# A change to a kernel

A Trainium2 kernel in Tile. Each change is traced through the code before it is run; then its result is given, and at the end why.

## The inputs

From the reference program:

~~~python
D_MODEL = 1024
BATCH = 1
SEQ = 1024
DEPTH = 1
DEC_BATCH = 8
DEC_SEQ = 4
PAST_LEN = 8192
PAGE_SIZE = 128
D_MIX = 2 * D_MODEL
POOL_WIDTH = D_MIX // 4
POOL_WINDOWS = (2, 4, 8, 16)
POOL_GROUPS = len(POOL_WINDOWS)
POOL_GDIM = POOL_WIDTH // POOL_GROUPS
POOL_BUF = max(POOL_WINDOWS) - 1
SSD_WIDTH = D_MIX // 2
SSD_HEAD_DIM = 64
SSD_HEADS = SSD_WIDTH // SSD_HEAD_DIM
SSD_GROUPS = 2
SSD_HPG = SSD_HEADS // SSD_GROUPS
SSD_STATE = 128
SSD_CHUNK = 128
SSD_GN = SSD_GROUPS * SSD_STATE
SSD_CONV_DIM = SSD_WIDTH + 2 * SSD_GN
CONV_WIDTH = 4
LRU_WIDTH = D_MIX // 4
LRU_HEADS = 8
LRU_HDIM = LRU_WIDTH // LRU_HEADS
LRU_C = 8.0
N_MEM = 256
MEM_HEADS = 4
MEM_HDIM = D_MODEL // MEM_HEADS
D_FF = -(-8 * D_MODEL // (3 * 256)) * 256
EPS = 1e-6
OFF_POOL = 0
OFF_Z = OFF_POOL + POOL_WIDTH
OFF_XBC = OFF_Z + SSD_WIDTH
OFF_DT = OFF_XBC + SSD_CONV_DIM
OFF_GATE = OFF_DT + SSD_HEADS
OFF_LRU = OFF_GATE + LRU_WIDTH
N_IN = OFF_LRU + LRU_WIDTH
F32 = jnp.float32
~~~

The reference program's inputs, by name, type and shape:

~~~text
x_prompt: float32 [1, 1024, 1024]
x_sample: float32 [8, 4, 1024]
mem_prompt: float32 [1, 256, 1024]
state_pool: float32 [1, 8, 15, 512]
state_ssd_conv: float32 [1, 8, 3, 1536]
state_ssd: float32 [1, 8, 16, 64, 128]
state_lru_conv: float32 [1, 8, 3, 512]
state_lru: float32 [1, 8, 512]
cache_mem_k: float32 [1, 8, 256, 4, 256]
cache_mem_v: float32 [1, 8, 256, 4, 256]
norm_mix: float32 [1, 1024]
w_in: float32 [1, 1024, 4112]
pool_w: float32 [1, 4, 128, 128]
pool_scale: float32 [1, 512]
ssd_conv_w: float32 [1, 4, 1536]
ssd_conv_b: float32 [1, 1536]
ssd_dt_bias: float32 [1, 16]
ssd_a_log: float32 [1, 16]
ssd_d: float32 [1, 16]
ssd_norm: float32 [1, 1024]
lru_conv_w: float32 [1, 4, 512]
lru_conv_b: float32 [1, 512]
lru_wa: float32 [1, 8, 64, 64]
lru_ba: float32 [1, 8, 64]
lru_wx: float32 [1, 8, 64, 64]
lru_bx: float32 [1, 8, 64]
lru_lambda: float32 [1, 512]
w_out: float32 [1, 2048, 1024]
norm_mem: float32 [1, 1024]
w_mem_q: float32 [1, 1024, 1024]
w_mem_k: float32 [1, 1024, 1024]
w_mem_v: float32 [1, 1024, 1024]
w_mem_o: float32 [1, 1024, 1024]
norm_ffn: float32 [1, 1024]
w_ffn_gate: float32 [1, 1024, 2816]
w_ffn_up: float32 [1, 1024, 2816]
w_ffn_down: float32 [1, 2816, 1024]
norm_final: float32 [1024]
~~~

## The kernel

This version passes the check below. Parts that the changes do not touch are left out, as marked.

~~~python
import heapq
import itertools
from contextlib import ExitStack
import concourse.bass as bass
import concourse.tile as tile
from concourse import mybir
from concourse._compat import with_exitstack
F32 = mybir.dt.float32
F32R = mybir.dt.float32r
AF = mybir.ActivationFunctionType
OP = mybir.AluOpType
PSUM = bass.MemoryType.PSUM
P = 128
SEQ, NB, NS = 1024, 8, 4
ST = NB * NS
T = SEQ + ST
CW = 352
NCH = 3
LASTP = SEQ - 2 * CW
DM = 1024
KD = DM // P
FF = 2816
FT = FF // P
NG, GK = 3, 3
F0 = NG * GK * 2
NB8 = ("B11", "B12", "B21", "B22", "T1", "T2", "T3", "T4")
LAST = ((0, 384), (384, 768), (768, T))
POOL_WINDOWS = (2, 4, 8, 16)
EPS = 1e-6
NCK = SEQ // P
CY = 15 + CW
TH = T // 2
HB = TH // 2
def _offsets():
    widths = dict(conv=16 * 5, pscale=4, gmix=8, gmem=8, gffn=8, gfin=8, gssd=8, dskip=8, alog=16, dtb=16,
                  lba=4, lbx=4, lam=4, lh0=32, sconv=288, lconv=96, icnt=64)
    out, at = {}, 0
    for k, w in widths.items():
        out[k] = (at, at + w)
        at += w
    return out, at
COFF, NCONST = _offsets()
MOFF = dict(tri=(0, 128), ident=(128, 256), tris=(256, 352), blk=(352, 448), bsel=(448, 456))
NMASK = 456
# ... lines 45 to 48 left out
NSMALL = _at
@with_exitstack
def hybrid_step(ctx, tc, xT, memT, consts_d, masks_d, wbd_d, poolw_d, spool_d, w_kv, w_xbc, w_dt, w_lg, w_pool, w_z, h0_d,
# ... lines 52 to 54 left out
    ctx.enter_context(tc.manual_schedule(engines={mybir.EngineType.PE, mybir.EngineType.SP}))
    cp = ctx.enter_context(tc.tile_pool(name="cp", bufs=1))
    wp = ctx.enter_context(tc.tile_pool(name="wp", bufs=2))
    sl = ctx.enter_context(tc.tile_pool(name="sl", bufs=28))
    ps_ = ExitStack()
    ps = ps_.enter_context(tc.tile_pool(name="ps", bufs=4, space=PSUM))
    dr = ctx.enter_context(tc.tile_pool(name="dr", bufs=1, space=bass.MemoryType.DRAM))
    cnt = [0]
    sm_bufs = 5
    def nm(s):
        cnt[0] += 1
        return f"{s}{cnt[0]}"
    def slot(dt=F32, name="s"):
        return sl.tile([P, T], dt, tag="slot", name=nm(name))
    now, queue = [0], []
    def spawn(gen):
        step(gen)
    def step(gen):
        n = next(gen, None)
        if n is not None:
            heapq.heappush(queue, (now[0] + n, next(order), gen))
    def tick():
        now[0] += 1
        while queue and queue[0][0] <= now[0]:
            step(heapq.heappop(queue)[2])
    def drain():
        while queue:
            tick()
    order = itertools.count()
    def mmps():
        return ps.tile([P, CW], F32, tag="mm", name=nm("mm"), bufs=3)
    def smps(shape=(P, 512), name="sm"):
        return ps.tile(list(shape), F32, tag="sm", name=nm(name), bufs=sm_bufs)
    def load_split(src, n, second):
        hi = wp.tile([P, n], F32R, tag="whi", name=nm("whi"), bufs=2, padded_shape=[P, 1024])
        lo = wp.tile([P, n], F32R, tag="wlo", name=nm("wlo"), bufs=2, padded_shape=[P, 1024])
        split_into(src, n, hi, lo, second)
        return hi, lo
    def split_into(src, n, hi, lo, second=nc.vector):
        for a in range(0, n, 512):
            b = min(a + 512, n)
            raw = wp.tile([P, b - a], F32, tag="wraw", name=nm("wraw"), bufs=3, padded_shape=[P, 512])
            nc.sync.dma_start(raw, src[:, a:b])
            nc.scalar.activation(hi[:, a:b], raw, AF.Copy)
            (second if a else nc.vector).tensor_tensor(lo[:, a:b], raw, hi[:, a:b].bitcast(F32), op=OP.subtract)
    def strips():
        lists = [(w_xbc[m], DM) for m in (8, 10, 0, 1, 2, 3, 9, 11, 4, 5, 6, 7)]
        lists += [(w_pool[g], DM) for g in range(4)]
        lists += [(w_lg[4 * j + t], DM) for t in range(4) for j in range(2)]
        lists += [(w_z[m], DM) for m in range(8)]
        mixers = len(lists)
        lists += [(w_out2[m], DM) for m in range(8)] + [(w_out1[m], DM) for m in range(8)]
        lists += [(w_q[m], DM) for m in range(8)]
        lists += [(w_o[0, m], 512) for m in range(8)]
        yield from one_ahead(lists, mixers)
    def one_ahead(lists, mixers=0):
        ahead = None
        for i, (s, n) in enumerate(lists):
            w, ahead = ahead, load_split(s, n, nc.gpsimd if i < mixers else nc.vector)
            if w is not None:
                yield w
        yield ahead
    weights = strips()
    def unit(out, w, xs, cols, kk):
        whi, wlo = w
        for k in range(kk):
            a, b = k * P, k * P + P
            xh, xl = xs[k]
            nc.tensor.matmul(out, whi[:, a:b], xh[:, cols], start=k == 0, stop=False)
            nc.tensor.matmul(out, whi[:, a:b], xl[:, cols], start=False, stop=False)
            nc.tensor.matmul(out, wlo[:, a:b], xh[:, cols], start=False, stop=k == kk - 1)
            if k == kk // 2 - 1:
                tick()
        tick()
    def ch(c):
        return slice(c * CW, (c + 1) * CW)
    cst = cp.tile([P, NCONST], F32, name="cst")
    msk = cp.tile([P, NMASK], F32, name="msk")
    ones = cp.tile([P, P], F32, name="ones")
    nc.vector.memset(ones, 1.0)
    def cc(name, i=None, n=1):
        a, b = COFF[name]
        return cst[:, a:b] if i is None else cst[:, a + i:a + i + n]
    def mk(name):
        a, b = MOFF[name]
        return msk[:, a:b]
# ... lines 141 to 143 left out
    sp = ctx.enter_context(tc.tile_pool(name="sp", bufs=2))
    def newton(r, v, q):
        nc.scalar.activation(q, v, AF.Sqrt)
        nc.vector.reciprocal(r, q)
        nc.vector.tensor_tensor(q, r, r, op=OP.mult)
        nc.vector.tensor_tensor(q, q, v, op=OP.mult)
        nc.vector.tensor_scalar(q, q, -0.5, 1.5, op0=OP.mult, op1=OP.add)
        nc.vector.tensor_tensor(r, r, q, op=OP.mult)
    ready = [True] * NCH
    def rstd(c, acc, rbc, n0=0, n1=2):
# ... lines 154 to 159 left out
        v = sp.tile([P, 3], F32, tag="nv", name=nm("nv"))
        r = sp.tile([P, 3], F32, tag="nr", name=nm("nr"))
        q = sp.tile([P, 3], F32, tag="nq", name=nm("nq"))
# ... lines 163 to 172 left out
    def scaled(c, fn):
        while not ready[c]:
            yield 1
        fn()
    def square_into(acc, src, first, tmp, eng=nc.gpsimd):
        if first:
            nc.scalar.activation(acc, src, AF.Square)
        else:
            nc.scalar.activation(tmp, src, AF.Square)
            eng.tensor_tensor(acc, acc, tmp, op=OP.add)
    def upair(hi, lo, src, gname, m, cols):
        nc.scalar.activation(hi[:, cols], src, AF.Copy, scale=cc(gname, m))
        nc.vector.scalar_tensor_tensor(lo[:, cols], src, cc(gname, m), hi[:, cols].bitcast(F32), op0=OP.mult, op1=OP.subtract)
    ya_dram = dr.tile([P, 8, T], F32, name="ya_dram")
    acs_dram = dr.tile([P, P], F32, name="acs_dram")
    h_dram = dr.tile([P, 8, T], F32, name="h_dram")
    hid_dram = dr.tile([P, FT // 2, 8, TH], F32, name="hid_dram")
    mx_ = ExitStack()
    tp = mx_.enter_context(tc.tile_pool(name="tp", bufs=2))
    sd = mx_.enter_context(tc.tile_pool(name="sd", bufs=1))
    outs = sd.tile([P, NSMALL], F32, name="outs")
    def so(name):
        a, b = SOFF[name]
        return outs[:, a:b]
    def token_rstd(acc, r, v, q):
        pv = smps(name="pv")
        for t in range(9):
            n = min(P, T - t * P)
            nc.tensor.matmul(pv[:n, t:t + 1], acc[:, t * P:t * P + n], ones[:, :1], start=True, stop=True)
        nc.gpsimd.memset(v, 1.0)
        nc.vector.tensor_scalar(v[:, :8], pv[:, :8], 1.0 / DM, EPS, op0=OP.mult, op1=OP.add)
        nc.vector.tensor_scalar(v[:ST, 8:], pv[:ST, 8:9], 1.0 / DM, EPS, op0=OP.mult, op1=OP.add)
        newton(r, v, q)
    kv_order = ExitStack()
    kv_order.enter_context(tc.manual_schedule(engines={mybir.EngineType.Activation, mybir.EngineType.DVE}))
# ... lines 208 to 210 left out
    raws = [slot(name="kvw")[:, :DM] for _ in range(6)]
    kvw = {}
    def issue(i, a=0, b=DM):
        nc.sync.dma_start(raws[i % 6][:, a:b], w_kv[i][:, a:b])
    def split(i, part=(0, DM)):
        if part[0] == 0:
            kvw[i] = slot(F32R, "kvh")[:, :DM], slot(F32R, "kvl")[:, :DM]
        b = slice(*part)
        hi, lo = (t[:, b] for t in kvw[i])
        nc.scalar.activation(hi, raws[i % 6][:, b], AF.Copy)
        nc.vector.tensor_tensor(lo, raws[i % 6][:, b], hi.bitcast(F32), op=OP.subtract)
    mem3 = memT.rearrange("(k p) m -> p k m", p=P)
    def load_mem(j, a, b):
        nc.sync.dma_start(mr[j][:, a:b], mem3[:, 4 * j + a:4 * j + b, :])
    def split_mem(j, a, b):
        for k in range(a, b, 2):
            e = min(k + 2, b)
            nc.scalar.activation(mhi[j][:, k:e], mr[j][:, k:e], AF.Copy)
            nc.vector.tensor_tensor(mlo[j][:, k:e], mr[j][:, k:e], mhi[j][:, k:e].bitcast(F32), op=OP.subtract)
# ... lines 230 to 250 left out
    def rstd_all():
        yield 0
        t9 = tp.tile([P, 27], F32, tag="cy", name="t9", bufs=5, padded_shape=[P, CY])
# ... lines 254 to 263 left out
    def norm_x(c):
        if c == 0:
            u.extend((slot(F32R, "uh"), slot(F32R, "ul")) for _ in range(KD))
        for k in range(KD):
            x, (hi, lo) = xs[k][:, ch(c)], u[k]
            nc.vector.scalar_tensor_tensor(x, x, cc("gmix", k), rb0[:, ch(c)], op0=OP.mult, op1=OP.mult)
            nc.scalar.activation(hi[:, ch(c)], x, AF.Copy)
            (nc.gpsimd if k % 2 else nc.vector).tensor_tensor(lo[:, ch(c)], x, hi[:, ch(c)].bitcast(F32), op=OP.subtract)
    def beside(i):
        if 0 <= i - 1 < KD:
            x = slot(name="x")
            nc.sync.dma_start(x, xT[(i - 1) * P:(i - 1 + 1) * P, :])
            xs.append(x)
        if i + 5 < 16:
            issue(i + 5)
        if i + 1 < 16:
            split(i + 1)
        k = i - 1 - 2
        if 0 <= k < KD:
            square_into(acc, xs[k], k == 0, slot(name="sq") if k else None, nc.vector if k > 4 else nc.gpsimd)
        if k == KD - 1 + 2:
            spawn(rstd_all())
    for m in range(8):
        beside(m)
        pk = ps.tile([P, 256], F32, tag="mm", name=nm("pk"), bufs=3)
        unit(pk, kvw[m], mpairs, slice(0, 256), KD)
        kt = tp.tile([P, 256], F32, tag="cy", name=nm("kt"), bufs=5, padded_shape=[P, CY])
        nc.scalar.activation(kt, pk, AF.Copy)
        nc.scalar.dma_start(ktT[m * P:(m + 1) * P, :], kt)
    wdt = tp.tile([P, KD * 16], F32, tag="cy", name="wdt", bufs=5, padded_shape=[P, CY])
# ... lines 294 to 297 left out
    pv = [ps.tile([P, 512], F32, tag="mm", name=nm("pvv"), bufs=3) for _ in range(3)] + [smps(name="pvv")]
# ... lines 299 to 304 left out
        whi, wlo = kvw[8 + k]
# ... lines 306 to 318 left out
    for i in range(2):
        for j in range(2):
            vn = sd.tile([P, 512], F32, tag="seg", name=nm("vn"), bufs=4)
# ... lines 322 to 328 left out
    def softplus(p, x, n):
        tt = lambda tag: tp.tile([P, n], F32, tag=tag, name=nm("sp"), bufs=1, padded_shape=[P, CY])
# ... lines 331 to 345 left out
    dA = sd.tile([P, 144], F32, name="dA")
    acs = sd.tile([P, 144], F32, name="acs")
    dst = sd.tile([P, 144], F32, name="dst")
    eacs = sd.tile([P, 144], F32, name="eacs")
    cd = sd.tile([P, 256], F32, name="cd")
    dt = sd.tile([P, 144], F32, name="dt")
    m4 = sd.tile([P, 4], F32, name="m4")
    hb = sd.tile([P, 8], F32, name="hb")
    def dt_unit(c):
        p = mmps()
        for k in range(KD):
            for j in range(2):
                nc.tensor.matmul(p, dpad3[:, k, :], u[k][j][:, ch(c)], start=k + j == 0, stop=k + j == KD)
        nc.scalar.activation(dtT[:48, ch(c)], p[:48], AF.Copy)
        if c == NCH - 1:
            spawn(time_steps())
    def time_steps():
        dts = tp.tile([48, 96], F32, tag="cy", name="dts", bufs=5, padded_shape=[P, CY])
# ... lines 364 to 369 left out
        dtx = tp.tile([P, 144], F32, tag="cy", name="dtx", bufs=5, padded_shape=[P, CY])
# ... lines 371 to 377 left out
        aneg = sd.tile([P, 16], F32, name="aneg")
# ... lines 379 to 382 left out
        dAb = tp.tile([ST, NB, 16], F32, tag="cy", name="dAb", bufs=5, padded_shape=[P, 23, 16])
# ... lines 384 to 386 left out
        spl = sd.tile([P, 4], F32, name="spl")
# ... lines 388 to 411 left out
        at = tp.tile([P, P], F32, tag="cy", name="acsT", bufs=5, padded_shape=[P, CY])
# ... lines 413 to 417 left out
    def conv_unit(c, psum, conv_i, sstate, pout, sout, prev, y):
        raw = tp.tile([P, 3 + CW], F32, tag="raw", name=nm("raw"), bufs=3)
# ... lines 420 to 429 left out
        if c == 2:
            rs = tp.tile([P, NB, 7], F32, tag="rs", name=nm("rs"), bufs=2)
# ... lines 432 to 439 left out
    def xbc_proj(tiles):
        for m in tiles:
# ... lines 442 to 444 left out
            for c in range(NCH):
# ... lines 446 to 449 left out
                y = tp.tile([P, CW], F32, tag="cy", name=nm("cy"), bufs=5, padded_shape=[P, CY])
# ... lines 451 to 456 left out
    def ssd_prompt(g):
        Bt, Ct = xbc[8 + g], xbc[10 + g]
        hs = sd.tile([P, 512], F32, tag=f"h{g}", name=nm("h"), bufs=1)
# ... lines 460 to 462 left out
        def load(c):
            segs = [sd.tile([P, 4, P], F32, tag="seg", name=nm("seg"), bufs=4) for _ in range(2)]
            for q in range(2):
                nc.sync.dma_start(segs[q], acs_dram[None, h0(c) + 4 * q:h0(c) + 4 * q + 4, :].to_broadcast([P, 4, P]))
            return segs
        def first(c, segs):
            ea = sd.tile([P, 4, P], F32, tag="ea", name=nm("ea"), bufs=1)
# ... lines 470 to 480 left out
            cbm = sd.tile([P, P], F32, tag="cbm", name=nm("cbm"), bufs=1)
            nc.vector.tensor_tensor(cbm, pcb[:, :P], tri, op=OP.mult)
            btok = sd.tile([P, P], F32, tag="btok", name=nm("btok"), bufs=1)
# ... lines 484 to 487 left out
            xdt = sd.tile([P, 512], F32, tag="xdt", name=nm("xdt"), bufs=2)
            nc.vector.tensor_tensor(r8(xdt), r8(px), bc8(dt, c), op=OP.mult)
            xdd = sd.tile([P, 512], F32, tag="xdd", name=nm("xdd"), bufs=1)
# ... lines 491 to 494 left out
        def second(c, segs, ea, xdt, xdd, btok):
            yt = sd.tile([P, 4, P], F32, tag="yt", name=nm("yt"), bufs=1)
# ... lines 497 to 528 left out
    def ssd_sample(g):
# ... lines 530 to 532 left out
        cs = sd.tile([P, ST], F32, tag="cs", name=nm("cs"), bufs=1)
        nc.scalar.activation(cs, Ct[:, tk], AF.Copy)
        rep3 = lambda t: t[:, None, tk].to_broadcast([P, 3, ST])
        ex = sd.tile([ST, 8, 64], F32, tag="hx", name=nm("ex"), bufs=1, padded_shape=[P, 8, 64])
        nc.vector.tensor_copy(ex, eacs[:ST, hsl][:, :, None].to_broadcast([ST, 8, 64]))
        r3 = [tp.tile([P, 96], F32, tag="r3", name=nm("r3"), bufs=5) for _ in range(5)]
# ... lines 539 to 546 left out
        ebc = sd.tile([P, 4, ST], F32, tag="ebc", name=nm("ebc"), bufs=1)
# ... lines 548 to 551 left out
        cbm = sd.tile([ST, ST], F32, tag="cbms", name=nm("cbms"), bufs=1)
        nc.vector.tensor_tensor(cbm, pcb[:ST, :ST], tris[:, :ST], op=OP.mult)
        b3 = sd.tile([96, P], F32R, tag="b3", name=nm("b3"), bufs=1)
# ... lines 555 to 560 left out
        xdt = sd.tile([96, 512], F32, tag=f"h{g}", name=nm("xdts"), bufs=1, padded_shape=[P, 512])
        nc.vector.tensor_tensor(r8(xdt), r8(px[:96]), bcs(dt), op=OP.mult)
        xdd = sd.tile([96, 512], F32, tag="hx", name=nm("xdds"), bufs=1, padded_shape=[P, 512])
        nc.vector.tensor_tensor(r8(xdd), r8(xdt), bcs(dst), op=OP.mult)
        x3 = sd.tile([96, 512], F32R, tag="x3", name=nm("x3"), bufs=1)
# ... lines 566 to 572 left out
        seg = sd.tile([ST, 8, ST], F32, tag="segs", name=nm("segs"), bufs=1)
# ... lines 574 to 579 left out
        ysm = sd.tile([P, 4, ST], F32, tag="ysm", name=nm("ysm"), bufs=1)
# ... lines 581 to 585 left out
        yof = sd.tile([P, 4, ST], F32, tag="yof", name=nm("yof"), bufs=1)
        tags = [f"h{g}", "hx"] + ["xdd", "yt", "ea"] * g
        ahead = len(tags) // 2
        h0s = []
        def load_state(b):
            h0s.append(sd.tile([P, 512], F32, tag=tags[b % len(tags)], name=nm("h0"), bufs=1))
            nc.sync.dma_start(h0s[-1], h0_d[b, :, g * 512:(g + 1) * 512])
        for b in range(ahead):
            load_state(b)
        for b in range(NB):
# ... lines 596 to 598 left out
            bm = sd.tile([96, P], F32R, tag="bm", name=nm("bm"), bufs=1)
# ... lines 600 to 617 left out
    def ssd():
        yield from ssd_prompt(0)
        spawn(ssd_sample(0))
        yield from ssd_prompt(1)
        yield from ssd_sample(1)
    def lru_unit(t, c, p, raw, wbd, a, s, xgs):
        xc = tp.tile([P, CW], F32, tag="cy", name=nm("xc"), bufs=5, padded_shape=[P, CY])
# ... lines 625 to 631 left out
        lt = lambda n: tp.tile([P, CW], F32, tag="l" + n, name=nm("l" + n), bufs=1, padded_shape=[P, CY])
# ... lines 633 to 640 left out
        xg = tp.tile([P, CW], F32, tag="px", name=nm("xg"), bufs=3, padded_shape=[P, CY])
# ... lines 642 to 652 left out
        tv = tp.tile([P, NB], F32, tag="tv", name=nm("tv"), bufs=2)
# ... lines 654 to 659 left out
    def gate_unit(t, c, p, s):
        gt = tp.tile([P, CW], F32, tag="cy", name=nm("gt"), bufs=5, padded_shape=[P, CY])
        nc.scalar.activation(gt, p, AF.Gelu_apprx_tanh)
        yield 4
        nc.vector.tensor_tensor(gt, s[:, ch(c)], gt, op=OP.mult)
        nc.scalar.dma_start(ya_dram[:, 4 + t, ch(c)], gt)
    def lru():
        for t in range(4):
            wbd = sd.tile([P, 2, P], F32, tag="wbd", name=nm("wbd"), bufs=2)
# ... lines 669 to 681 left out
    H = 15
    def pool_unit(g, win, c, p, raws, pw):
        n = CW if c < 2 else LASTP
        raw = tp.tile([P, H + CW], F32, tag="px", name=nm("praw"), bufs=3)
# ... lines 686 to 691 left out
        if c == 2:
            rs = tp.tile([P, NB, H + NS], F32, tag="prs", name=nm("prs"), bufs=1)
# ... lines 694 to 697 left out
        pl = tp.tile([P, CW], F32, tag="cy", name=nm("pl"), bufs=5, padded_shape=[P, CY])
        s, L, d, i, lo = raw, H + n, 1, 0, 0
        while d < win:
            o = tp.tile([P, H + CW], F32, tag=("li", "lh")[i], name=nm("pws"), bufs=1)
# ... lines 702 to 705 left out
        if c == 0:
            e = tp.tile([P, 16], F32, tag="pe", name=nm("pe"), bufs=1)
            nc.vector.tensor_tensor(e, s[:, H:H + 16], cc("icnt", g * 16, 16), op=OP.mult)
            nc.vector.tensor_tensor(pl[:, :16], e, raw[:, H:H + 16], op=OP.subtract)
        if c == 2:
            s, d, i, lo = rs, 1, 0, 0
            while d < win:
                o = tp.tile([P, NB, H + NS], F32, tag=f"psb{i}", name=nm("psb"), bufs=1)
# ... lines 714 to 720 left out
        ya = tp.tile([P, CW], F32, tag="lr", name=nm("ya"), bufs=1, padded_shape=[P, CY])
        nc.scalar.activation(ya, pp, AF.Copy, scale=cc("pscale", g))
        nc.scalar.dma_start(ya_dram[:, g, ch(c)], ya)
    def pool():
        for g, win in enumerate(POOL_WINDOWS):
            pw = sd.tile([P, P], F32, tag="wbd", name=nm("pw"), bufs=2, padded_shape=[P, 2 * P])
            nc.sync.dma_start(pw, poolw_d[:, g])
            w = next(weights)
            raws = []
            for c in range(NCH):
                p = mmps()
                unit(p, w, u, ch(c), KD)
                spawn(pool_unit(g, win, c, p, raws, pw))
    z_pairs = []
    z_acc = []
    def z_proj(ms):
        for m in ms:
            if m == 0:
                z_acc.extend(sd.tile([P, CW], F32, tag="seg", name=nm("zacc"), bufs=4, padded_shape=[P, 512]) for _ in range(NCH))
# ... lines 740 to 742 left out
            for c in range(NCH):
                p = mmps()
                unit(p, w, u, ch(c), KD)
                zt = tp.tile([P, CW], F32, tag="cy", name=nm("zt"), bufs=5, padded_shape=[P, CY])
# ... lines 747 to 749 left out
                sq = tp.tile([P, CW], F32, tag="cy", name=nm("sq"), bufs=5, padded_shape=[P, CY]) if m else None
# ... lines 751 to 768 left out
    rp = ctx.enter_context(tc.tile_pool(name="rp", bufs=1))
    rbc = rp.tile([P, T], F32, tag="rbc", name="rbc_ssd")
    bp_ = ExitStack()
    bp = bp_.enter_context(tc.tile_pool(name="bp", bufs=1))
    h = [bp.tile([P, T], F32, tag="h", name=nm("h"), bufs=8) for _ in range(8)]
# ... lines 774 to 777 left out
    def reload():
        for i in range(8):
            t = bp.tile([P, T], F32, tag="yr", name=nm("yr"), bufs=2)
            nc.sync.dma_start(t, ya_dram[:, i, :])
            hi, lo = slot(F32R, "yh"), slot(F32R, "yl")
            nc.scalar.activation(hi, t, AF.Copy)
            nc.vector.tensor_tensor(lo, t, hi.bitcast(F32), op=OP.subtract)
            ypairs.append((hi, lo))
            yield 5
    spawn(reload())
    for m in range(8):
# ... lines 789 to 791 left out
        for c in range(NCH):
            p = mmps()
            unit(p, w, z_pairs, ch(c), 8)
            def evac(m=m, c=c, p=p):
                t = bp.tile([P, CW], F32, tag="ev", name=nm("ev"), bufs=3)
                nc.vector.tensor_tensor(t, p, rbc[:, ch(c)], op=OP.mult)
                nc.gpsimd.tensor_tensor(h[m][:, ch(c)], h[m][:, ch(c)], t, op=OP.add)
# ... lines 799 to 801 left out
    def residual(m, c, p, acc, first, gname, tmp, last=True):
        hc = h[m][:, ch(c)]
        nc.vector.tensor_tensor(hc, hc, p, op=OP.add)
        if last:
            square_into(acc, hc, first, tmp)
            if gname:
                upair(*u[m], hc, gname, m, ch(c))
    acc = rp.tile([P, T], F32, tag="acc", name="acc_mem", bufs=1)
    for m in range(8):
        w = next(weights)
        for c in range(NCH):
            p = mmps()
            unit(p, w, ypairs, ch(c), 8)
            tmp = bp.tile([P, CW], F32, tag="ev", name=nm("ev"), bufs=3)
# ... lines 816 to 818 left out
    s2 = ctx.enter_context(tc.tile_pool(name="s2", bufs=1))
    slot2 = lambda dt, name: s2.tile([P, T], dt, tag="slot2", name=nm(name), bufs=5)
    with ExitStack() as at:
        ap = at.enter_context(tc.tile_pool(name="ap", bufs=1))
        o = [None] * 8
        qq = [None] * 8
        rt = ap.tile([P, 9], F32, name="rt")
        nrt = ap.tile([P, 9], F32, name="nrt")
        def score_scale():
            yield 4
            token_rstd(acc, rt, *(ap.tile([P, 9], F32, name=t) for t in ("tv", "tq")))
            nc.vector.tensor_scalar(rt, rt, 1.0 / 16, None, op0=OP.mult)
            nc.vector.tensor_scalar(nrt, rt, -1.0, None, op0=OP.mult)
        def softmax(src, rows, out, t):
            mx = sp.tile([P, 1], F32, tag="mx", name=nm("mx"), bufs=4)
            sm = sp.tile([P, 1], F32, tag="smx", name=nm("smx"), bufs=4)
            nc.vector.tensor_reduce(mx[:rows], src, axis=mybir.AxisListType.X, op=OP.max)
            nc.vector.tensor_tensor(mx[:rows], mx[:rows], nrt[:rows, t:t + 1], op=OP.mult)
            nc.scalar.activation(out, src, AF.Exp, scale=rt[:rows, t:t + 1], bias=mx[:rows], accum_out=sm[:rows])
            nc.vector.reciprocal(sm[:rows], sm[:rows])
            nc.vector.tensor_scalar(out, out, sm[:rows], None, op0=OP.mult)
        def halves(hi, lo, src, eng=nc.vector):
            nc.scalar.activation(hi, src, AF.Copy)
            eng.tensor_tensor(lo, src, hi.bitcast(F32), op=OP.subtract)
        def q_proj(ms):
            for m in ms:
                qq[m] = (slot(F32R, "qh"), slot(F32R, "ql"))
                w = next(weights)
                for c in range(NCH):
                    p = mmps()
                    unit(p, w, u, ch(c), KD)
                    halves(qq[m][0][:, ch(c)], qq[m][1][:, ch(c)], p)
        def raw_tile(src):
            t = ap.tile([P, 2, 256], F32, tag="kvraw", name=nm("kvraw"), bufs=3)
            nc.sync.dma_start(t, src)
            return t
        def cache_pairs():
            ahead = []
            for hd in range(4):
                for src in (kc_d, vc_d):
                    for b in range(NB):
                        hi = ap.tile([P, 2, 256], F32R, tag="kvhi", name=nm("kvhi"), bufs=3)
                        lo = ap.tile([P, 2, 256], F32R, tag="kvlo", name=nm("kvlo"), bufs=3)
                        halves(hi, lo, raw_tile(src[hd, b]), nc.gpsimd if b % 2 else nc.vector)
                        ahead.append((hi, lo))
                        if len(ahead) > 2:
                            yield ahead.pop(0)
            yield from ahead
        def memory_pair(src):
            t = slot2(F32R, "mem")[:, :DM].rearrange("p (s k m) -> p s k m", s=2, k=2)
            halves(t[:, 0], t[:, 1], raw_tile(src))
            return t
        diag = rp.tile([P, T], F32R, tag="rbc", name="diag")
        nc.gpsimd.memset(diag.bitcast(F32), 0.0)
        twice = ap.tile([2 * ST, ST], F32, name="twice")
# ... lines 874 to 876 left out
        def cached(name, side):
# ... lines 878 to 890 left out
            out = ap.tile([2 * ST, 256], F32, tag="cout", name=nm("cout"), bufs=1)
            nc.scalar.activation(out, pr, AF.Copy)
            return out
        def sample_head(hd):
            def queries(k, hi, lo):
                for part, src in ((hi, qq[2 * hd + k][0]), (lo, qq[2 * hd + k][1])):
                    nc.scalar.activation(part, smp(src[:, SEQ:]).bitcast(F32), AF.Copy)
# ... lines 898 to 901 left out
            pr = ap.tile([P, 256], F32, tag="prob", name=nm("probs"), bufs=4)
# ... lines 903 to 915 left out
        def load_keys():
            a = len(kps) * 256
            kps.append(memory_pair(ktT[a:a + 256, :].rearrange("(k p) m -> p k m", p=P)))
        def head(hd):
# ... lines 920 to 926 left out
            for lt in range(13):
                if lt < 8:
# ... lines 929 to 933 left out
                    prs[lt] = ap.tile([P, 256], F32, tag="prob", name=nm("prob"), bufs=4)
                    softmax(pss, P, prs[lt], lt)
                if 2 <= lt < 10:
                    i = lt - 2
                    if i % 2 == 0:
                        pts[i // 2] = ap.tile([P, 2, 2, 256], F32R, tag="pt", name=nm("pt"), bufs=2)
# ... lines 940 to 957 left out
        def opairs(g):
            r = []
            for m in range(4 * g, 4 * g + 4):
                hi, lo = slot(F32R, "oh"), slot2(F32R, "ol") if m == 4 else slot(F32R, "ol")
                for c in range(NCH):
                    nc.scalar.activation(hi[:, ch(c)], o[m][:, ch(c)], AF.Copy)
                    nc.vector.tensor_tensor(lo[:, ch(c)], o[m][:, ch(c)], hi[:, ch(c)].bitcast(F32), op=OP.subtract)
                r.append((hi, lo))
            return r
        spawn(score_scale())
        pairs = cache_pairs()
# ... lines 969 to 978 left out
        def w_o_first(op):
            for m in range(8):
                w = next(weights)
                if m < 7:
                    nc.sync.dma_start(h[m + 1], h_dram[:, m + 1, :])
                for c in range(NCH):
                    p = mmps()
                    unit(p, w, op, ch(c), 4)
                    residual(m, c, p, None, False, None, None, last=False)
# ... lines 988 to 990 left out
        rbc = rp.tile([P, T], F32, tag="rbc", name="rbc_ffn")
    fp_ = ExitStack()
    fp = fp_.enter_context(tc.tile_pool(name="fp", bufs=1, reuse_waits="tile"))
    def both(t, c):
        return t.rearrange("p (s t) -> p s t", s=2)[:, :, c * HB:(c + 1) * HB]
    def rstd2(c):
        pv = smps(name="pv")
        cuts = [(2 * s + i, s * TH + c * HB + i * P, P) for s in range(2) for i in range(2)]
        cuts += [(4 + s, s * TH + c * HB + 2 * P, HB - 2 * P) for s in range(2)]
        for i, a, n in cuts:
            nc.tensor.matmul(pv[:n, i:i + 1], acc[:, a:a + n], ones[:, :1], start=True, stop=True)
        v, r, q = (sp.tile([P, 6], F32, tag=t, name=nm(t)) for t in ("nv", "nr", "nq"))
        nc.gpsimd.memset(v, 1.0)
        nc.vector.tensor_scalar(v[:, :4], pv[:, :4], 1.0 / DM, EPS, op0=OP.mult, op1=OP.add)
        nc.vector.tensor_scalar(v[:HB - 2 * P, 4:], pv[:HB - 2 * P, 4:6], 1.0 / DM, EPS, op0=OP.mult, op1=OP.add)
        newton(r, v, q)
        yield 2
        for s in range(2):
            pb = smps(name="pb")
            a0 = s * TH + c * HB
            for i, a, n in cuts:
                if a0 <= a < a0 + HB:
                    nc.tensor.transpose(pb[:, a - a0:a - a0 + n], r[:n, i:i + 1].to_broadcast([n, P]), ident[:n, :n])
            nc.scalar.activation(rbc[:, a0:a0 + HB], pb[:, :HB], AF.Copy)
    X, UN, T4 = {}, {}, {}
    def pair(hi, lo, src):
        nc.scalar.activation(hi, src, AF.Copy)
        nc.vector.tensor_tensor(lo, src, hi.bitcast(F32), op=OP.subtract)
    def four(t):
        return t.rearrange("p (s t) -> p s t", s=4)
    def normed(c, n0, n1):
        yield n0
        yield from rstd2(c)
        for k in range(4):
            UN[k, c] = u4 = four(slot(name="un"))
            for j in range(2):
                nc.scalar.activation(u4[:, 2 * j:2 * j + 2], both(h[k + 4 * j], c), AF.Copy, scale=cc("gffn", k + 4 * j))
                (nc.gpsimd if j else nc.vector).tensor_tensor(u4[:, 2 * j:2 * j + 2], u4[:, 2 * j:2 * j + 2], both(rbc, c),
                                                              op=OP.mult)
            for j in range(2):
                x = four(slot(F32R, "x"))
                pair(x[:, :2], x[:, 2:], u4[:, 2 * j:2 * j + 2])
                for i in range(2):
                    X[f"B{j + 1}{i + 1}", k, c] = x[:, i], x[:, 2 + i]
            if n1 and k < 3:
                yield n1
    def sums(c, n1):
        T4[c] = four(slot2(F32, "t4"))
        for k in range(4):
            u4 = UN.pop((k, c))
            tt = fp.tile([P, 4, HB], F32, tag="as", name=nm("tt"), bufs=2)
            nc.vector.tensor_tensor(tt[:, 0:2], u4[:, 1::2], u4[:, 0:2], op=OP.subtract)
            nc.vector.tensor_tensor(tt[:, 2], u4[:, 3], tt[:, 0], op=OP.subtract)
            nc.vector.tensor_tensor(T4[c][:, k], u4[:, 2], tt[:, 2], op=OP.subtract)
            x = four(slot(F32R, "x"))
            pair(x[:, :2], x[:, 2:], tt[:, 0:2])
            X["T1", k, c], X["T3", k, c] = (x[:, 0], x[:, 2]), (x[:, 1], x[:, 3])
            if k % 2 == 0:
                second = four(slot(F32R, "x"))
            hi, lo = X["T2", k, c] = second[:, k % 2 * 2], second[:, k % 2 * 2 + 1]
            pair(hi, lo, tt[:, 2])
            yield n1
    def last_sums():
        for c in range(2):
            for k in range(4):
                X["T4", k, c] = X.pop(("B12", k, c))
                pair(*X["T4", k, c], T4[c][:, k])
    held = []
    def hold():
        m = len(held)
        if m % 2 == 0:
            hold.at = [(wp if m < 4 else fp).tile([P, DM], F32R, tag=t if m < 4 else "b" + t, name=nm(t), bufs=2) for t in ("whi", "wlo")]
        hi, lo = (t[:, m % 2 * 512:m % 2 * 512 + 512] for t in hold.at)
        split_into(w_o[1, m], 512, hi, lo)
        held.append((hi, lo))
    def lefts(pairs):
        raws = []
        def load(i):
            r = [fp.tile([P, DM], F32, tag="ar", name=nm("ar"), bufs=4, padded_shape=[P, T]) for _ in range(2)]
            n = pairs[i][2]
            for k in range(2):
                for t, src in zip(r, pairs[i]):
                    nc.sync.dma_start(t[:, k * n:k * n + n], src[:, k * n:k * n + n])
            raws.append(r)
        load(0)
        for i, (_, _, z) in enumerate(pairs):
            (a11, a12), (a21, a22) = [(t[:, :z], t[:, z:2 * z]) for t in raws.pop(0)]
            if i + 1 < len(pairs):
                load(i + 1)
            if i < 2:
                for srcs in ((a11, a12), (a21, a22)):
                    yield [split_left(srcs, z)]
                continue
            sa, sb = (fp.tile([P, DM], F32, tag="as", name=nm("as"), bufs=2, padded_shape=[P, T]) for _ in range(2))
            s1, s2, s3, s4 = sa[:, :z], sa[:, z:2 * z], sb[:, :z], sb[:, z:2 * z]
            nc.gpsimd.tensor_tensor(s1, a21, a22, op=OP.add)
            nc.gpsimd.tensor_tensor(s3, a11, a21, op=OP.subtract)
            nc.vector.tensor_tensor(s2, s1, a11, op=OP.subtract)
            nc.vector.tensor_tensor(s4, a12, s2, op=OP.subtract)
            for srcs in ((a11, s2), (a12, s3), (s1, a22), (s4,)):
                hi, lo = split_left(srcs, z)
                yield [(hi[:, a:a + z], lo[:, a:a + z]) for a in range(0, len(srcs) * z, z)]
    tiles = itertools.count()
    def split_left(srcs, z):
        pool, b = (fp, "b") if next(tiles) % 2 else (wp, "")
        hi, lo = (pool.tile([P, DM], F32R, tag=b + t, name=nm(t), bufs=2) for t in ("whi", "wlo"))
        for j, src in enumerate(srcs):
            a = slice(j * z, j * z + z)
            nc.scalar.activation(hi[:, a], src, AF.Copy)
            nc.vector.tensor_tensor(lo[:, a], src, hi[:, a].bitcast(F32), op=OP.subtract)
        return hi, lo
    batches = []
    def fetch():
        x = next(gen, None)
        if x is not None:
            batches.append(x)
        return x
    def block():
        while len(batches) <= 2 and fetch():
            pass
        w = batches[0].pop(0)
        if not batches[0]:
            batches.pop(0)
        return w
    PRODUCTS = ("B11", 0, True), ("T2", 1, True), ("B21", 0, False), ("T3", 1, False), ("T1", 2, True), ("T4", 3, True), ("B22", 2, False)
    NF2 = FT // 2
    GW = 2 * GK * P
# ... lines 1118 to 1120 left out
    hold()
    for c in range(2):
        for m in range(8):
            while len(held) < min(m + 2, 8):
                hold()
            for s in range(2):
                cols = slice(s * TH + c * HB, s * TH + (c + 1) * HB)
                p = mmps()[:, :HB]
                unit(p, held[m], op1, cols, 4)
                nc.vector.tensor_tensor(h[m][:, cols], h[m][:, cols], p, op=OP.add)
            if m:
                sq = fp.tile([P, 2, HB], F32, tag="sq2", name=nm("sq"), bufs=2)
                nc.scalar.activation(sq, both(h[m], c), AF.Square)
                nc.gpsimd.tensor_tensor(both(acc, c), both(acc, c), sq, op=OP.add)
            else:
                nc.scalar.activation(both(acc, c), both(h[m], c), AF.Square)
            if c and m % 2:
                fetch()
            if c:
                nc.scalar.dma_start(h_dram[:, m, :], h[m])
        if c == 0:
            spawn(normed(0, 4, 6))
    drain()
    ps_.close()
    sm_bufs = 2
    ps_ = ExitStack()
    ps = ps_.enter_context(tc.tile_pool(name="ps2", bufs=2, space=PSUM, reuse_waits="tile"))
    DOWN = ("B11", 0, True), ("T2", 1, True), ("B21", 0, False), ("T3", 2, True), ("T1", 3, True), ("T4", 2, False), ("B22", 3, False)
    def product(i, w, G, c, kk, k0=0, table=PRODUCTS):
        xb, g, begins = table[i]
        whi, wlo = w
        for k in range(kk):
            a, b = k * P, k * P + P
            xh, xl = X[xb, k0 + k, c]
            out = G[g][:, c, :HB]
            nc.tensor.matmul(out, whi[:, a:b], xh, start=begins and k == 0, stop=False, skip_group_check=True)
            nc.tensor.matmul(out, whi[:, a:b], xl, start=False, stop=False, skip_group_check=True)
            nc.tensor.matmul(out, wlo[:, a:b], xh, start=False, stop=k == kk - 1, skip_group_check=True)
        tick()
    def strassen(kk, after, by_part=False, k0=0, table=PRODUCTS):
        G = {}
        if by_part:
            ws = [block() for _ in range(7)]
            for c in range(2):
                for i in range(7):
                    g = PRODUCTS[i][1]
                    if g not in G:
                        G[g] = ps.tile([P, 2, 512], F32, tag="st", name=nm("st"), bufs=3)
                    product(i, ws[i], G, c, kk)
                    after(i, slice(c, c + 1), G)
                G = {}
            return
        for i in range(7):
            g = table[i][1]
            if g not in G:
                G[g] = ps.tile([P, 2, 512], F32, tag="st", name=nm("st"), bufs=3)
            w = block()
            for c in range(2):
                product(i, w, G, c, kk, k0, table)
            after(i, slice(0, 2), G)
    def temps():
        t = slot2(F32, "tm")
        return [t[:, i * TH:(i + 1) * TH].rearrange("p (c t) -> p c t", c=2) for i in range(2)]
    rights = iter([(f"{PRODUCTS[i][0]}", g * GK + k) for g in range(NG) for i in range(7) for k in range(GK)])
    hids = []
    def load_right(wait):
        b, f = next(rights)
        t = slot(F32R, "xd")
        hi, lo = t[:, :TH], t[:, TH:]
        nc.sync.dma_start(lo.bitcast(F32), hid_dram[:, f, NB8.index(b)])
        hids.append(t)
        def split():
            yield wait
            nc.scalar.activation(hi, lo.bitcast(F32), AF.Copy)
            nc.vector.tensor_tensor(lo, lo.bitcast(F32), hi.bitcast(F32), op=OP.subtract)
            for c in range(2):
                X[b, 4 + f, c] = hi[:, c * HB:(c + 1) * HB], lo[:, c * HB:(c + 1) * HB]
        spawn(split())
    def load_h(m):
        h[m] = slot(name="h") if m < 3 else slot2(F32, "h")
        nc.sync.dma_start(h[m], h_dram[:, m, :])
    hid, ws = [], []
    def load_hidden():
        f = F0 + len(hid)
        hi, lo = slot(F32R, "hh"), slot(F32R, "hl")
        nc.sync.dma_start(lo.bitcast(F32), hid_dram[:, f // 2, f % 2 * 2:f % 2 * 2 + 2].rearrange("p s t -> p (s t)"))
        hid.append((hi, lo))
        yield 6
        nc.scalar.activation(hi, lo.bitcast(F32), AF.Copy)
        nc.vector.tensor_tensor(lo, lo.bitcast(F32), hi.bitcast(F32), op=OP.subtract)
    def last_strip():
        t = slot(F32R, "wd")
        m, nf = len(ws), FT - F0
        ws.append((t[:, :nf * P], t[:, nf * P:2 * nf * P]))
        raw = wp.tile([P, nf * P], F32, tag="wraw", name=nm("wraw"), bufs=3)
        nc.sync.dma_start(raw, w_down[m, :, F0 * P:])
        yield 4
        hi, lo = ws[m]
        nc.scalar.activation(hi, raw, AF.Copy)
        nc.vector.tensor_tensor(lo, raw, hi.bitcast(F32), op=OP.subtract)
    tail = [load_hidden] * 4 + [last_strip] * 8
    room = [0]
    def feed(n, wait=6):
        room[0] += n
        while len(hids) < 7 * NG * GK and room[0] >= 1:
            load_right(wait if wait else 3 + len(hids) * 3 // 4)
            room[0] -= 1
        while len(hids) == 7 * NG * GK and tail and room[0] >= (2 if tail[0] is load_hidden else 1):
            room[0] -= 2 if tail[0] is load_hidden else 1
            spawn(tail.pop(0)())
    add, sub, mul = OP.add, OP.subtract, OP.mult
    def keep(f, ga, v):
        s11, s12, s21, s22 = ga
# ... lines 1234 to 1238 left out
        else:
            parts = enumerate(ga)
        yield 2
        for n, t in parts:
            if n == 4 and f < NG * GK:
                yield 6
            nc.sync.dma_start(hid_dram[:, f, n], t.rearrange("p c t -> p (c t)"))
    def beside():
        yield from normed(1, 2, 1)
        yield 1
        yield from sums(0, 2)
        yield from sums(1, 2)
    spawn(beside())
    g2 = [slot2(F32, "tm") for _ in range(2)]
    w4 = [batches.pop(0)[0] for _ in range(4)]
    for c in range(2):
        for n in range(4):
            whi, wlo = w4[n]
            st = ps.tile([P, 2, 512], F32, tag="st", name=nm("st"), bufs=3)
            for t in range(2):
                out = st[:, t, :HB]
                for i in range(8):
                    a, b = i * P, i * P + P
# ... lines 1262 to 1277 left out
    for f in range(1, NF2):
# ... lines 1279 to 1305 left out
        def up(i, cs, G):
# ... lines 1307 to 1326 left out
            if f == NF2 - 1 and cs.start == 0 and i == 6:
                feed(12, 0)
                load_h(0)
                load_h(1)
            elif f == NF2 - 1 and cs.start == 1:
                feed({0: 2, 4: 4, 5: 3}.get(i, 0), 8)
        strassen(4, up, f == NF2 - 1)
        spawn(keep(f, ga, (v22, v12, v21, v11)))
    W = []
    for g in range(NG):
        for m in range(4):
            if g == 0 and m < 3:
                for i in (2 * m + 2, 2 * m + 3):
                    load_h(i)
            if (g, m) == (0, 0):
                feed(2)
            if g == 0:
                if m % 2 == 0:
# ... lines 1345 to 1348 left out
            def down(i, cs, G):
                at = G[DOWN[i][1]][:, cs, :HB]
                if (g, i) == (0, 0):
                    nc.scalar.activation(W[m], at, AF.Copy)
                else:
                    to = (W[m], W[m], h11, h22, h22, h21, h12)[i]
                    nc.vector.tensor_tensor(to, to, at, op=add)
                if g == NG - 1 and i == 1:
                    for x in (h22, h21, h12):
                        nc.gpsimd.tensor_tensor(x, x, W[m], op=add)
                if m == 3:
                    feed(3)
            strassen(GK, down, k0=4 + g * GK, table=DOWN)
    while tail:
        spawn(tail.pop(0)())
    drain()
    ps_.close()
    sm_bufs = 5
    ps_ = ExitStack()
    ps = ps_.enter_context(tc.tile_pool(name="ps3", bufs=4, space=PSUM, reuse_waits="tile"))
    if True:
        def finish(a, b, sq, n0, n1):
            yield n0
            n = b - a
            pv = smps(name="pv")
            v, r, q = (fp.tile([P, 4], F32, tag=t, name=nm(t), bufs=2) for t in ("fv", "fr", "fq"))
# ... lines 1375 to 1393 left out
        for a, b in LAST:
            for m in range(8):
                p = ps.tile([P, b - a], F32, tag="mm", name=nm("mm"), bufs=3)
# ... lines 1397 to 1399 left out
                sq = fp.tile([P, b - a], F32, tag="ar", name=nm("sq"), bufs=4, padded_shape=[P, T])
# ... lines 1401 to 1411 left out
_OUTS = dict(yT=(DM, T), ktT=(DM, 256), vN=(256, DM), smallo=(P, NSMALL), pssd=(P, DM), sssd=(NB, P, DM))
def _layout(i):
    import numpy as np
    c = np.ascontiguousarray
    def strips(w, kk=None):
        k, m = w.shape
        return c(w.reshape(k // P, P, m // P, P).transpose(2, 1, 0, 3).reshape(m // P, P, k))
    def feat(v):
        f = v.shape[-1]
        v = v.reshape(-1, f // P, P)
        return c(v.transpose(2, 1, 0)).reshape(P, -1)
    def rows(v):
        return np.broadcast_to(v.reshape(1, -1), (P, v.size))
# ... lines 1425 to 1444 left out
    m[:ST, 256:352] = np.tile((ss <= ls) & (ss // NS == ls // NS), 3)
    m[:ST, 352:448] = np.tile(ss // NS == ls // NS, 3)
# ... lines 1447 to 1473 left out
    at = [2 * GK * g + 2 * k + j for g in range(NG) for j in range(2) for k in range(GK)] + list(range(F0, FT))
# ... lines 1475 to 1481 left out
    def back(name, *lead):
        a, b = SOFF[name]
        n = int(np.prod(lead))
        return c(s[:, a:b].reshape(P, -1, n).transpose(2, 1, 0).reshape(1, *lead, -1))
# ... lines 1486 to 1491 left out
def kernel(**inputs):
    import numpy as np
    import concourse.bacc as bacc
    from concourse.bass_utils import run_bass_kernel_spmd
    arrays = _layout({k: np.asarray(v) for k, v in inputs.items()})
    nc = bacc.Bacc("TRN2", target_bir_lowering=False, num_devices=1, dynamic_dma_scratch_size=1024)
    args = {k: nc.dram_tensor(k, a.shape, mybir.dt.from_np(a.dtype), kind="ExternalInput").ap() for k, a in arrays.items()}
    args |= {k: nc.dram_tensor(k, s, F32, kind="ExternalOutput").ap() for k, s in _OUTS.items()}
    with tile.TileContext(nc) as tc:
        hybrid_step(tc, **args)
    r = run_bass_kernel_spmd(nc, [arrays], core_ids=[0])
    return _unlayout(r.results[0])
~~~

## The check

Each version is built for the chip and then run in the instruction-level simulator with its race detector on. The run must end, and the outputs must be finite and agree with the reference within bounds. A version can fail by a data race, a semaphore race, a deadlock, NaN or inf, wrong values, a read of memory that it has not written, or a refusal by the build. The simulator fills memory that was never written with NaN and refuses most reads of bytes that still belong to an earlier tile. Tile gives a tile its slot at its first write; tiles of one tag take their slots in the order in which the code first writes them, while other ready work may be reordered; a deadlock over slots is found when the kernel is built.

## Change 1, to the kernel above

~~~diff
--- before.py
+++ after.py
@@ -993,7 +993,7 @@
     fp = fp_.enter_context(tc.tile_pool(name="fp", bufs=1, reuse_waits="tile"))
     def both(t, c):
         return t.rearrange("p (s t) -> p s t", s=2)[:, :, c * HB:(c + 1) * HB]
-    def rstd2(c):
+    def rstd2(c, n):
         pv = smps(name="pv")
         cuts = [(2 * s + i, s * TH + c * HB + i * P, P) for s in range(2) for i in range(2)]
         cuts += [(4 + s, s * TH + c * HB + 2 * P, HB - 2 * P) for s in range(2)]
@@ -1004,7 +1004,7 @@
         nc.vector.tensor_scalar(v[:, :4], pv[:, :4], 1.0 / DM, EPS, op0=OP.mult, op1=OP.add)
         nc.vector.tensor_scalar(v[:HB - 2 * P, 4:], pv[:HB - 2 * P, 4:6], 1.0 / DM, EPS, op0=OP.mult, op1=OP.add)
         newton(r, v, q)
-        yield 2
+        yield n
         for s in range(2):
             pb = smps(name="pb")
             a0 = s * TH + c * HB
@@ -1018,27 +1018,30 @@
         nc.vector.tensor_tensor(lo, src, hi.bitcast(F32), op=OP.subtract)
     def four(t):
         return t.rearrange("p (s t) -> p s t", s=4)
-    def normed(c, n0, n1):
+    def normed(c, n0, n1, n2):
         yield n0
-        yield from rstd2(c)
-        for k in range(4):
+        yield from rstd2(c, n1)
+        def norm(k):
             UN[k, c] = u4 = four(slot(name="un"))
             for j in range(2):
                 nc.scalar.activation(u4[:, 2 * j:2 * j + 2], both(h[k + 4 * j], c), AF.Copy, scale=cc("gffn", k + 4 * j))
                 (nc.gpsimd if j else nc.vector).tensor_tensor(u4[:, 2 * j:2 * j + 2], u4[:, 2 * j:2 * j + 2], both(rbc, c),
                                                               op=OP.mult)
+        norm(0)
+        for k in range(4):
+            yield n2
+            if k < 3:
+                norm(k + 1)
             for j in range(2):
                 x = four(slot(F32R, "x"))
-                pair(x[:, :2], x[:, 2:], u4[:, 2 * j:2 * j + 2])
+                pair(x[:, :2], x[:, 2:], UN[k, c][:, 2 * j:2 * j + 2])
                 for i in range(2):
                     X[f"B{j + 1}{i + 1}", k, c] = x[:, i], x[:, 2 + i]
-            if n1 and k < 3:
-                yield n1
     def sums(c, n1):
         T4[c] = four(slot2(F32, "t4"))
         for k in range(4):
             u4 = UN.pop((k, c))
-            tt = fp.tile([P, 4, HB], F32, tag="as", name=nm("tt"), bufs=2)
+            tt = four(slot2(F32, "tt"))
             nc.vector.tensor_tensor(tt[:, 0:2], u4[:, 1::2], u4[:, 0:2], op=OP.subtract)
             nc.vector.tensor_tensor(tt[:, 2], u4[:, 3], tt[:, 0], op=OP.subtract)
             nc.vector.tensor_tensor(T4[c][:, k], u4[:, 2], tt[:, 2], op=OP.subtract)
@@ -1072,27 +1075,40 @@
                 for t, src in zip(r, pairs[i]):
                     nc.sync.dma_start(t[:, k * n:k * n + n], src[:, k * n:k * n + n])
             raws.append(r)
+        def cut(i):
+            return [(t[:, :pairs[i][2]], t[:, pairs[i][2]:2 * pairs[i][2]]) for t in raws[i]]
+        def sum_tile():
+            return fp.tile([P, DM], F32, tag="as", name=nm("as"), bufs=2, padded_shape=[P, T])
+        def first_sum(i):
+            z, (_, (a21, a22)) = pairs[i][2], cut(i)
+            sa[i] = sum_tile()
+            nc.gpsimd.tensor_tensor(sa[i][:, :z], a21, a22, op=OP.add)
+        sa = {}
         load(0)
         for i, (_, _, z) in enumerate(pairs):
-            (a11, a12), (a21, a22) = [(t[:, :z], t[:, z:2 * z]) for t in raws.pop(0)]
+            (a11, a12), (a21, a22) = cut(i)
             if i + 1 < len(pairs):
                 load(i + 1)
             if i < 2:
-                for srcs in ((a11, a12), (a21, a22)):
+                for n, srcs in enumerate(((a11, a12), (a21, a22))):
                     yield [split_left(srcs, z)]
                 continue
-            sa, sb = (fp.tile([P, DM], F32, tag="as", name=nm("as"), bufs=2, padded_shape=[P, T]) for _ in range(2))
-            s1, s2, s3, s4 = sa[:, :z], sa[:, z:2 * z], sb[:, :z], sb[:, z:2 * z]
-            nc.gpsimd.tensor_tensor(s1, a21, a22, op=OP.add)
+            if i not in sa:
+                first_sum(i)
+            ta, tb = sa.pop(i), sum_tile()
+            s1, s2, s3, s4 = ta[:, :z], ta[:, z:2 * z], tb[:, :z], tb[:, z:2 * z]
             nc.gpsimd.tensor_tensor(s3, a11, a21, op=OP.subtract)
             nc.vector.tensor_tensor(s2, s1, a11, op=OP.subtract)
-            nc.vector.tensor_tensor(s4, a12, s2, op=OP.subtract)
-            for srcs in ((a11, s2), (a12, s3), (s1, a22), (s4,)):
+            for n, srcs in enumerate(((a11, s2), (a12, s3), (s1, a22), (s4,))):
                 hi, lo = split_left(srcs, z)
+                if n == 1:
+                    nc.vector.tensor_tensor(s4, a12, s2, op=OP.subtract)
+                if n == 2 and i + 1 < len(pairs):
+                    first_sum(i + 1)
                 yield [(hi[:, a:a + z], lo[:, a:a + z]) for a in range(0, len(srcs) * z, z)]
     tiles = itertools.count()
     def split_left(srcs, z):
-        pool, b = (fp, "b") if next(tiles) % 2 else (wp, "")
+        pool, b = (fp, "b") if next(tiles) % 4 > 1 else (wp, "")
         hi, lo = (pool.tile([P, DM], F32R, tag=b + t, name=nm(t), bufs=2) for t in ("whi", "wlo"))
         for j, src in enumerate(srcs):
             a = slice(j * z, j * z + z)
@@ -1105,8 +1121,8 @@
         if x is not None:
             batches.append(x)
         return x
-    def block():
-        while len(batches) <= 2 and fetch():
+    def block(ahead=2):
+        while len(batches) <= ahead and fetch():
             pass
         w = batches[0].pop(0)
         if not batches[0]:
@@ -1118,6 +1134,8 @@
     gen = lefts([(w_gu[j, 2 * f], w_gu[j, 2 * f + 1], 512) for f in range(NF2) for j in range(2)] +
                 [(w_down[2 * m, :, g * GW:(g + 1) * GW], w_down[2 * m + 1, :, g * GW:(g + 1) * GW], GK * P)
                  for g in range(NG) for m in range(4)])
+    order_ = ExitStack()
+    order_.enter_context(tc.manual_schedule(engines={mybir.EngineType.Activation, mybir.EngineType.DVE, mybir.EngineType.Pool}))
     hold()
     for c in range(2):
         for m in range(8):
@@ -1139,7 +1157,7 @@
             if c:
                 nc.scalar.dma_start(h_dram[:, m, :], h[m])
         if c == 0:
-            spawn(normed(0, 4, 6))
+            spawn(normed(0, 5, 5, 4))
     drain()
     ps_.close()
     sm_bufs = 2
@@ -1160,7 +1178,7 @@
     def strassen(kk, after, by_part=False, k0=0, table=PRODUCTS):
         G = {}
         if by_part:
-            ws = [block() for _ in range(7)]
+            ws = [block(0) for _ in range(7)]
             for c in range(2):
                 for i in range(7):
                     g = PRODUCTS[i][1]
@@ -1168,6 +1186,8 @@
                         G[g] = ps.tile([P, 2, 512], F32, tag="st", name=nm("st"), bufs=3)
                     product(i, ws[i], G, c, kk)
                     after(i, slice(c, c + 1), G)
+                    if c and i in (1, 3, 5):
+                        fetch()
                 G = {}
             return
         for i in range(7):
@@ -1244,7 +1264,7 @@
                 yield 6
             nc.sync.dma_start(hid_dram[:, f, n], t.rearrange("p c t -> p (c t)"))
     def beside():
-        yield from normed(1, 2, 1)
+        yield from normed(1, 4, 3, 1)
         yield 1
         yield from sums(0, 2)
         yield from sums(1, 2)
@@ -1325,9 +1345,10 @@
                 vec(u2, u2, at(2), op=add)
                 vec(s12[:, cs], s12[:, cs], u2, op=mul)
             if f == NF2 - 1 and cs.start == 0 and i == 6:
-                feed(12, 0)
+                feed(7, 0)
                 load_h(0)
                 load_h(1)
+                feed(5, 0)
             elif f == NF2 - 1 and cs.start == 1:
                 feed({0: 2, 4: 4, 5: 3}.get(i, 0), 8)
         strassen(4, up, f == NF2 - 1)
@@ -1362,6 +1383,7 @@
     while tail:
         spawn(tail.pop(0)())
     drain()
+    order_.close()
     ps_.close()
     sm_bufs = 5
     ps_ = ExitStack()
~~~

### Trace

1. Hunks in order.
- `rstd2(c, n)` ends its first half with `yield n`.
- `normed` takes a third delay, moves scaling into `norm(k)` and runs it one k ahead of the `pair` splits (tag "slot", dict `UN`).
- `sums` takes `tt` from "slot2" (5 buffers) instead of "as".
- `lefts` keeps `raws`, adds `first_sum`, delays `s4`, and issues the next pair's `s1` at n == 2.
- `split_left` cycles wp, wp, fp, fp.
- `block(ahead)` is new; the by-part path uses `block(0)` and `fetch()` at c=1, i=1,3,5.
- Activation, DVE and Pool join manual order from `hold()` to the `drain()` before `order_.close()`.
- `feed(12, 0)` becomes 7, two `load_h`, then 5.

2. `rstd2`: is `n` still the argument at `yield n`? `for i, a, n in cuts:` rebinds it. HB = 264, so the last cut has n = 264-256 = 8. Both calls yield 8, not 5 and 3. This alters timing only; whether a consumer now runs first must be counted in ticks.

3. First call, `normed(0, 5, 5, 4)`, spawned after c=0. The rstd matmuls come at tick 5, `norm(0)` at 13, and splits at 17, 21, 25, 29. The c=1 half gives 8 m × 2 s × 2 ticks = 32, and `drain()` follows. All `X` entries for c=0 exist before f=0 starts.

4. Second call, `normed(1, 4, 3, 1)` in `beside`. Tick 4 is rstd, 12 is `norm(0)`, and splits run at 13 to 16. `sums(0)` runs at 17, 19, 21, 23 and `sums(1)` at 25, 27, 29, 31. The f=0 loop's ticks are in lines left out (1262-1277). Two ticks per t, as in `unit`, would give 16 per c and 32 in all, so k=3 at 16 and the last sum at 31 would just arrive. The old schedule ended at 22 and needed T2 for c=1 in the second f=1 product pair, so without a drain at least 19 ticks exist. No missing key is shown by printed lines, but the margin is narrower than intended.

5. Order inside `normed`: `norm(0)` writes `UN[0, c]`; trip k writes `UN[k+1]`, then splits `UN[k, c]`; k=3 writes none. `sums` pops only afterwards. Each read follows its write under the same name.

6. Slots for tag "slot" during `normed(1)`: c=0 holds 4 un + 8 x = 12. Even if all 8 h tiles also sat there (their allocation is left out), that is 20. `norm(0)` makes 21 and is the last read of h[0] and h[4], giving 19. `norm(1)` makes 20, then 18; two x make 20. The end is 24 of 28. One-ahead scaling fits.

7. `tt` in "slot2": T = 1056 and `four` gives [P,4,264], the old shape. Indices 0, 1, 2 are written before the reads; index 3 is neither written nor read. Live at once: two `g2`, two `T4`, one `tt` = 5 of 5. Each `tt` is fully read by `pair` before the next is made. Any further slot2 use in f=0 would be in left-out lines and cannot be settled. The printed count closes exactly.

8. "as", bufs=2. For pair i, `ta` holds s1 and s2, `tb` holds s3 and s4. At n == 2, s2's last read (`s4`, issued at n == 1) and s1's split are already issued. `first_sum(i + 1)` therefore reuses `ta` with every reader earlier in order. The next `tb` is first written after n == 3 has split s4. `s4` is written at n == 1 and read at n == 3.

9. "ar", bufs=4, two tiles per load. `load(i+1)` takes the buffers of pair i-1, whose readers are all issued. `first_sum(i+1)` reads the raw tiles that `load(i+1)` wrote, with z from `pairs[i+1]`, so the 512 to 384 change at `w_down` is handled. For i=2, `if i not in sa` makes the first sum. The list `raws` keeps only Python references.

10. Weight tiles, in strict Activation order. `held` uses wp A (m 0,1), wp B (2,3), fp A (4,5), fp B (6,7). Fetches at c=1, m=1,3,5,7 take wp A, wp B, fp A, fp B, each after that tile's last `unit`. The old alternation would have asked for fp A at m=3. The new cycle matches.

11. Middle trip: `block(2)` fetches batch j when j-2 and j-1 remain, and j-4's products are already issued. Tile j uses the buffer of j-4. No forward wait arises.

12. By-part: two batches remain from the gate product; `block(0)` fetches the third and fourth, four tiles in all. A fifth would have waited for c=1 products issued later. At c=1, after i=1, 3, 5, the tiles of products 0-1, 2-3, 4-5 are finished, and each `fetch` takes exactly that buffer. DOWN begins with three batches.

13. Manual order: can an earlier instruction need a later one on a blocked queue? PSUM "st" buffers are released by `after`, issued right behind each product. `s3` and `first_sum` on Pool are SBUF-only, as the Trainium skill's PSUM page demands of GpSimd. Left-out lines of `keep` remain unjudged; its printed part yields only before DMAs on SP.

14. `feed(7, 0)`, two loads, `feed(5, 0)`: 14 tiles as before. c=0 frees 8 B + 4 T1/T3 + 2 T2 = 14. The c=1 feeds wait only on PE products that do not depend on them, and their splits follow 8 ticks later.

15. Forecast: no certain fault. The shadowed `n` costs delay, not order, if f=0 ticks as counted. The riskiest access is the reuse of weight tiles and "as" under strict order, closed by `next(tiles) % 4 > 1`, `block(0)` and the placement of `first_sum`. Residual doubt lies in slot2 at 5 of 5 and the late `sums`. A pass is expected.

Verdict before the run: it passes the check (chance of passing: 70 in 100).

### Result

The version passed the check. It also gave the right result on a Trainium2 chip.

## Why change 1 passed

A near version deadlocked:

~~~text
DeadlockException: Deadlock detected!
Tile fv2718_19654 (needed by I-19657, InstMemset from kernel.py::1395) is waiting for a slot of tag 'fv' of pool 'fp' (bufs=2); all of that tag's slots are held by fv2679_19316, fv2700_19497.
Tile whi2368_16567 (needed by I-16569, InstActivation from kernel.py::1115) is waiting for a slot of tag 'whi' of pool 'wp' (bufs=2); all of that tag's slots are held by whi2353_16452, whi2356_16511.
[cut]
~~~

From that version to this one:

~~~diff
--- before.py
+++ after.py
@@ -1122,6 +1122,6 @@
             batches.append(x)
         return x
-    def block():
-        while len(batches) <= 2 and fetch():
+    def block(ahead=2):
+        while len(batches) <= ahead and fetch():
             pass
         w = batches[0].pop(0)
@@ -1179,5 +1179,5 @@
         G = {}
         if by_part:
-            ws = [block() for _ in range(7)]
+            ws = [block(0) for _ in range(7)]
             for c in range(2):
                 for i in range(7):
@@ -1187,4 +1187,6 @@
                     product(i, ws[i], G, c, kk)
                     after(i, slice(c, c + 1), G)
+                    if c and i in (1, 3, 5):
+                        fetch()
                 G = {}
             return
~~~

The likeliest place to break is the by-part call in `strassen`. All seven weights are taken before any product: `ws = [block(0) for _ in range(7)]`. Products 0-1, 2-3, 4-5 and 6 use four weight tiles, filling both slots of `whi` in `wp` and both of `bwhi` in `fp`.

Two batches remain from the gate product, so `block(0)` fetches exactly two more. The later `fetch()` calls at c=1, i = 1, 3, 5 each follow the last product of the tile whose slot they take.

The near version's `block()` kept two batches ahead there, so it asked for a fifth tile. The message matches: `whi2368_16567` waits in pool `wp`, whose two slots are held by `whi2353_16452` and `whi2356_16511`, likely the first two up tiles.

Those are freed only by c=1 products. The c=0 pass opens four `st` groups with three buffers, so PE needs evacuations first, and these follow the blocked split in the now manual Activation and DVE order. The `fv` line is likely a consequence.

The starting kernel used `block()` too, but without `order_` other ready work could pass the split. The deciding rule, manual order plus slot reuse, comes from the code and message.

The trace in hindsight. Step 12 decided it: "A fifth would have waited for c=1 products issued later" is the near version's deadlock.

One false step. Step 3: "All `X` entries for c=0 exist before f=0 starts". Only the 16 B entries do; T1, T2 and T3 for c=0 come from `sums(0)` at ticks 17 to 23 of step 4, and T4 from `last_sums`.

Step 4 guessed the f=0 ticks from left-out lines; step 13 leaned on partly unseen `up` and `keep`; step 7 could not see all of f=0's `slot2` use. The pass settles these doubts for this build: the sums arrive in time and slot2 suffices.

To carry over. When a change puts the weight-splitting engines into manual order, count prefetched tiles against the slots at every place that takes several weights before their products, and check that each extra fetch follows the last reader of the slot it needs.
